# A change to a kernel

A Trainium2 kernel in raw Bass. Each change is traced through the code before it is run; then its result is given, and at the end why.

## The inputs

From the reference program:

~~~python
D_MODEL = 1024
BATCH = 1
SEQ = 512
DEPTH = 2
PLE_DIM = 256
Q_BLOCK = 128
RNN_WIDTH = 512
RNN_BLOCKS = 8
CONV_WIDTH = 4
LRU_C = 8.0
DSA_HEADS = 8
DSA_HEAD_DIM = 64
IDX_HEADS = 4
IDX_DIM = 64
DSA_TOPK_MAX = 256
MLA_HEADS = 16
MLA_Q_LORA = 512
MLA_KV_LORA = 256
MLA_NOPE = 64
MLA_ROPE = 32
MLA_V = 64
ROPE_BASE = 10000.0
D_FF = 4 * D_MODEL
DN_ALPHA = (2 * DEPTH) ** 0.25
DN_BETA = (8 * DEPTH) ** -0.25
LN_EPS = 1e-5
RMS_EPS = 1e-6
N_EVEN = (DEPTH + 1) // 2
N_ODD = DEPTH // 2
EVEN_SPLITS = (RNN_WIDTH, RNN_WIDTH, DSA_HEADS * DSA_HEAD_DIM, DSA_HEAD_DIM, DSA_HEAD_DIM,
               IDX_HEADS * IDX_DIM, IDX_DIM, IDX_HEADS)
EVEN_IN = sum(EVEN_SPLITS)
EVEN_MIX = RNN_WIDTH + DSA_HEADS * DSA_HEAD_DIM
MLA_DOWN = MLA_Q_LORA + MLA_KV_LORA + MLA_ROPE
MLA_MIX = MLA_HEADS * MLA_V
CTX_LEN = 256
GRID_W = 64
BLOCK = 128
WINDOW = 128
EPS = 1e-6
N_MOD = 6
D_FF_2 = 4 * D_MODEL
A_HEADS = 4
A_HEAD_DIM = D_MODEL // 8
A_WIDTH = A_HEADS * A_HEAD_DIM
B_HEADS = 8
def setup_inputs(seed=0):
    out = dict(first_inputs(seed))
    for name, value in second_inputs(seed + 1).items():
        if name != "x":
            out[name + "_2"] = value
    return out
def setup_inputs(seed=0):
    import zlib
    import numpy as np
    out = dict(_drawn_inputs(seed))
    spreads = {}
    factors = {'hy_conv_b': 6.707,
     'hy_ga_b': 8.0,
     'hy_gx_b': 8.0,
     'mla_q_norm': 8.0,
     'mla_kv_norm': 8.0,
     'norm1_g_2': 3.348,
     'mlstm_norm_g_2': 8.0,
     'swa_q_norm_g_2': 8.0,
     'swa_k_norm_g_2': 8.0,
     'swa_sink_2': 8.0,
     'c_q_norm_g_2': 8.0,
     'c_k_norm_g_2': 8.0}
    for name, (base, spread) in spreads.items():
        noise = np.random.default_rng([zlib.crc32(name.encode()), seed]).standard_normal(out[name].shape)
        drawn = base * np.exp(spread * noise) if base else spread * noise
        out[name] = __import__('jax').numpy.asarray(drawn.astype(out[name].dtype))
    for name, factor in factors.items():
        out[name] = (out[name] * factor).astype(out[name].dtype)
    return out
~~~

## The kernel

This version passes the check below. Parts that the changes do not touch are left out, as marked.

~~~python
from contextlib import ExitStack
import concourse.bass as bass
from concourse import mybir
F32 = mybir.dt.float32
ALU = mybir.AluOpType
ACT = mybir.ActivationFunctionType
AX = mybir.AxisListType
P = 128
D = 1024
KD = D // P
LAT, CTX = 512, 256
TOK = LAT + CTX
LT, CT = LAT // P, CTX // P
ALPHA = (2 * 2) ** 0.25
LN_EPS, RMS_EPS = 1e-5, 1e-6
NEG = -1e30
TAKEN = -3e38
RNN = 512
RC = RNN // P
DSA_H, DSA_D, TOPK = 8, 64, 128
IDX_H, IDX_D = 4, 64
MLA_H, NOPE, ROPE, MLA_V = 16, 64, 32, 64
QL, KVL = 512, 256
A_H = 4
B_H, B_KV, B_D = 8, 2, 64
C_H, C_KV = 8, 2
N_MOD = 6
FF = 4 * D
GROUPS = 4
CW = 512
NW = 2
WORK = 30200
CONST_SIZES = [("ident", P), ("ones", P), ("ones64", P), ("rot64", P), ("rot128", P), ("after", P), ("before", P),
               ("dist", LAT), ("pick", 4 * P), ("cosB", LAT), ("sinB", LAT), ("cosC", LAT), ("sinC", LAT),
               ("cosM", LAT), ("sinM", LAT), ("eps", 2)]
CONST = {}
# ... lines 37 to 40 left out
NCONST = _at
ROW_SIZES = [("ln1_g", 16), ("ln1_b", 16), ("ln2_g", 16), ("ln2_b", 16), ("conv_w", 16), ("conv_b", 4), ("ga_b", 4),
# ... lines 43 to 45 left out
ROW = {}
# ... lines 47 to 50 left out
NROW = _at
assert ROW["norm1"] == P and NROW == 2 * P
PLAN_A = [("hy_xr", 4), ("hy_yr", 4), ("hy_q", 4), ("hy_ki", 4), ("hy_v", 1), ("hy_gate", 8), ("idx", 6),
          ("dsa", 4 * DSA_H), ("hy_out", 8), ("ln_m0", 1), ("ln_v0", 1), ("ple_g0", 8), ("ple_p0", 8), ("mlp0", 64),
          ("ln_m1", 1), ("ln_v1", 1),
          ("mla_cq", 4), ("mla_kv", 2), ("mla_kr", 1), ("mla_s", 2), ("uq", 12), ("ukv", 16),
          ("mla", 4 * MLA_H), ("mla_out", 8), ("ln_m2", 1), ("ln_v2", 1), ("ple_g1", 8), ("ple_p1", 8),
          ("mlp1", 64), ("ln_m3", 1), ("ln_v3", 1),
          ("ada", 24),
          ("rms0", 1), ("ab_q", 4), ("ab_k", 4), ("ab_v", 6), ("ab_o", 4), ("ab_qb", 4), ("ab_kb", 2), ("ab_vb", 1),
          ("ab_g", 4), ("ab_n", 6), ("ab_r", 6), ("carry", 1), ("lstm", 48), ("swa", LT * B_H), ("swc", CT * B_H),
          ("ab_out", 8), ("rms1", 1), ("mlp2", 64),
          ("rms2", 1), ("c_q", 8), ("c_k", 2), ("c_v", 2), ("c_n", 10), ("c_r", 10), ("cat", LT * C_H), ("c_out", 8),
          ("rms3", 1), ("mlp3", 64)]
PLAN_B = [("load", 17), ("dsa", 4 * DSA_H), ("dsa_o", 4), ("mla", 4 * MLA_H), ("mla_o", 8), ("ka", 6), ("cols", 1),
          ("lstm", 48), ("hs", 8), ("swa", 6 * B_H), ("swa_o", 4), ("swc", CT * B_H), ("swc_o", 4),
          ("cat", 2 * LT * C_H), ("cat_o", 8), ("out", 8)]
def bases(plan):
    at, base = 0, {}
    for name, n in plan:
        base[name] = at
        at += n
    return base
BASE_A, BASE_B = bases(PLAN_A), bases(PLAN_B)
def build(nc, d, consts, out):
    with ExitStack() as ctx:
        def sb(name, shape):
            return ctx.enter_context(nc.sbuf_tensor(name, shape, F32))
        def sem(name):
            return ctx.enter_context(nc.semaphore(name))
# ... lines 81 to 85 left out
        mod = sb("mod", [P, 2, N_MOD * KD, 2])
        wbuf = sb("wbuf", [P, NW, 8, CW])
        work = sb("work", [P, WORK])
        psA = ctx.enter_context(nc.psum_tensor("psA", [P, 2, 1024], F32))
        psB = ctx.enter_context(nc.psum_tensor("psB", [P, 2, 512], F32))
        psO = ctx.enter_context(nc.psum_tensor("psO", [P, 1024], F32))
        C = {name: const[:, a:b] for name, (a, b) in CONST.items()}
        ident, ones = C["ident"], C["ones"]
        eps_ln, eps_rms = C["eps"][:, 0:1], C["eps"][:, 1:2]
        def vec(name, j):
            return vecT[:, ROW[name] + j:ROW[name] + j + 1]
        cursor = [0]
        def area(*shape, at=None):
            if at is not None:
                cursor[0] = at
            n = 1
            for s in shape:
                n *= s
            v = work[:, cursor[0]:cursor[0] + n]
            cursor[0] += n
            assert cursor[0] <= WORK, cursor[0]
            if len(shape) == 2:
                return v.rearrange("p (a b) -> p a b", b=shape[1])
            if len(shape) == 3:
                return v.rearrange("p (a b c) -> p a b c", b=shape[1], c=shape[2])
            if len(shape) == 4:
                return v.rearrange("p (a b c e) -> p a b c e", b=shape[1], c=shape[2], e=shape[3])
            return v
        xn, cn, pn, rows = area(LT, D, at=0), area(CT, D), area(2, LT, 256), area(2, P)
        hT, acc, gT = area(KD, TOK, at=0), area(KD, TOK), area(KD, TOK)
        nrm, rstd = area(TOK), area(TOK)
        xpad = area(RC, LAT + 3, at=0)
        xc, yg, qT = area(RC, LAT), area(RC, LAT), area(RC, LAT)
        kT, iqT, ikT, vN, iw = area(LAT), area(2, LAT), area(LAT), area(LT, DSA_D), area(LT, IDX_H)
        gr, gi, t2, mixT0 = area(RC, LAT), area(RC, LAT), area(RC, LAT), area(KD, LAT)
        isc, relu, pens = area(LAT), area(2, LAT), area(4, LAT)
        prob0, turn0, biasb = area(2, LAT), area(LAT), area(2, LAT)
        gw = area(2, RC, P)
        on0 = gr
        lru = area(RC, LAT, at=0)
        qf, kf, vM = area(MLA_H, LAT, at=0), area(MLA_H, LAT), area(LT, MLA_H * MLA_V)
        cqT, ckvT, sq1, rs1 = area(4, LAT), area(2, LAT), area(4, LAT), area(2, LAT)
        rt, krt = area(2, LAT), area(2, LAT)
        on1 = area(LT, D, at=2 * MLA_H * LAT + LT * D)
        prob1, turn1 = area(2, LAT), area(LAT)
        mixT1 = area(KD, LAT, at=0)
        mixT2 = area(KD, TOK, at=0)
        qkb = area(6, TOK)
        vb = area(6, P)
        stage2 = cursor[0]
        qaT, kaT, kaN = area(A_H, TOK), area(A_H, TOK), area(6, A_H * P)
# ... lines 137 to 139 left out
        hs = area(6, A_H, P, at=late)
        R0, R1, R2, R3 = area(2, TOK, at=0), area(2, TOK), area(2, TOK), area(2, TOK)
        sqb, rsb, rtb = area(TOK, at=0), area(TOK), area(LAT)
        Cn = area(2, A_H, P + 1, at=0)
        lw = area(2, 4, P + 1)
        row_out = [R1, gF, R2, R0, R3]
        prob2, turn2 = area(2, 640, at=stage2), area(2, 512)
        on2 = area(LT, 512)
        mixT3 = area(KD, LAT, at=0)
        qC = area(KD, LAT, at=KD * TOK)
        kC, vC = area(C_KV, TOK), area(6, 256)
        sqc, rsc, rtc = area(TOK), area(TOK), area(LAT)
        prob3, turn3, on3 = area(2, TOK), area(2, 512), area(LT, D)
        const_in, rows_in, x_in, p_in, bias_in = (sem(n) for n in
                                                 ("const_in", "rows_in", "x_in", "p_in", "bias_in"))
        gates_in = sem("gates_in")
        a_ready, a_free = [sem(f"a_ready{i}") for i in range(2)], [sem(f"a_free{i}") for i in range(2)]
        b_ready, b_free = [sem(f"b_ready{i}") for i in range(2)], [sem(f"b_free{i}") for i in range(2)]
        w_landed = [sem(f"w_landed{i}") for i in range(NW)]
# ... lines 159 to 161 left out
        S = {n: sem(n) for n in (
# ... lines 163 to 166 left out
        def A(stage, j):
            n = BASE_A[stage] + j
            return n % 2, n // 2
        def B(stage, j):
            n = BASE_B[stage] + j
            return n % 2, n // 2
        def get_a(eng, stage, j, more=0):
            s, c = A(stage, j)
            eng.wait_ge(a_ready[s], more + (c + 1))
            return psA[:, s, :], a_free[s]
        def get_b(eng, stage, j):
            s, c = B(stage, j)
            eng.wait_ge(b_ready[s], c + 1)
            return psB[:, s, :], b_free[s]
        def emptied(eng, stage, j):
            s, c = A(stage, j)
            eng.wait_ge(a_free[s], c + 1)
        def turned(eng, stage, j):
            s, c = B(stage, j)
            eng.wait_ge(b_free[s], c + 1)
        met = {}
        def meet(eng):
            met[eng.engine] = met.get(eng.engine, 0) + 1
            eng.drain().then_inc(stage_over, 1)
            eng.wait_ge(stage_over, 4 * met[eng.engine])
        def tile_cols(w, a, b, kt=KD):
            return w[:, a:b].rearrange("(k p) c -> p k c", p=P), kt, b - a
        chunks = []
        def chunk(stage, last, *copies):
            slot, pairs = wbuf[:, len(chunks) % NW], []
            for col, src, kt, cols, *pitch in copies:
                if isinstance(cols, int):
                    pairs.append((slot[:, 0:kt, col:col + cols], src))
                else:
                    pitch = pitch[0] if pitch else cols[1]
                    for k in range(kt):
                        dst = slot[:, k, :].rearrange("p (h c) -> p h c", c=pitch)
                        h0, c0 = col // pitch, col % pitch
                        pairs.append((dst[:, h0:h0 + cols[0], c0:c0 + cols[1]], src[:, k]))
            chunks.append((stage, last, pairs))
        def mlp_chunks(name):
            for n in range(4 * GROUPS):
                chunks.append((name, (name, 16 * (n // 4) + 4 * (n % 4) + 3), None))
# ... lines 210 to 216 left out
        def out_chunks(stage, w):
            for c in range(2):
                chunk(stage, (stage, 4 * c + 3), (0, *tile_cols(w, c * 512, c * 512 + 512)))
        def ple_chunks(l):
            for c in range(2):
                chunk(f"ple{l}", (f"ple_g{l}", 4 * c + 3), (0, *tile_cols(d["ple_w_gate"][l], c * 512, c * 512 + 512)))
            for c in range(2):
                chunk(f"ple{l}", (f"ple_p{l}", 4 * c + 3),
                      (0, *tile_cols(d["ple_w_proj"][l], c * 512, c * 512 + 512, 2)))
        out_chunks("hy_out", d["hy_w_out"][0])
        ple_chunks(0)
        mlp_chunks("mlp0")
        w = d["mla_w_down"][0]
        chunk("mla", ("mla_cq", 3), (0, *tile_cols(w, 0, 512)))
        chunk("mla", ("mla_kr", 0), (0, *tile_cols(w, 512, 800)), (288, *tile_cols(w, 784, 800)),
              (304, *tile_cols(w, 768, 784)))
        w = d["mla_w_uq"][0]
        def head_cols(w, kt, h0, width, a, b):
            v = w.rearrange("(k p) (h c) -> p k h c", p=P, c=width)[:, :, h0:h0 + 4, a:b]
            return v, kt, (4, b - a)
        for c in range(4):
            chunk("uq", ("uq", 3 * c + 2), (0, *head_cols(w, 4, 4 * c, 96, 0, 64)),
                  (256, *head_cols(w, 4, 4 * c, 96, 64, 96)), (384, *head_cols(w, 4, 4 * c, 96, 80, 96), 32),
                  (400, *head_cols(w, 4, 4 * c, 96, 64, 80), 32))
        w = d["mla_w_ukv"][0]
        for c in range(4):
            chunk("ukv", ("ukv", 4 * c + 3), (0, *head_cols(w, 2, 4 * c, 128, 0, 64)),
                  (256, *head_cols(w, 2, 4 * c, 128, 64, 128)))
        out_chunks("mla_out", d["mla_w_out"][0])
        ple_chunks(1)
        mlp_chunks("mlp1")
        for l in range(2):
            for c in range(12):
                chunk("ada", ("ada", 12 * l + c), (0, *tile_cols(d["ada_w_2"][l], c * 512, c * 512 + 512)))
        w = d["ab_w_in_2"][0]
        for c, name in enumerate(("ab_q", "ab_k", "ab_v", "ab_o")):
            chunk("ab", (name, 5 if name == "ab_v" else 3), (0, *tile_cols(w, c * 512, c * 512 + 512)))
        chunk("ab", ("ab_qb", 3), (0, *tile_cols(w, 2064, 2576)))
        chunk("ab", ("ab_g", 3), (0, *tile_cols(w, 2576, 2640)), (64, *tile_cols(w, 2576, 2640)),
              (128, *tile_cols(w, 2640, 2704)), (192, *tile_cols(w, 2640, 2704)),
# ... lines 257 to 265 left out
        first_chunk, landed = {}, []
        count = [0] * NW
        for n, (stage, _, copies) in enumerate(chunks):
# ... lines 269 to 271 left out
        MLP = {"mlp0": (d["mlp_w1"][0], d["mlp_w2"][0]), "mlp1": (d["mlp_w1"][1], d["mlp_w2"][1]),
               "mlp2": (d["mlp_w1_2"][0], d["mlp_w2_2"][0]), "mlp3": (d["mlp_w1_2"][1], d["mlp_w2_2"][1])}
        def weights(pe, stage, j, more=0):
            n = first_chunk[stage] + j
            pe.wait_ge(w_landed[n % NW], more + landed[n])
            return wbuf[:, n % NW]
        def dsa_logits(qt, h):
            r = slice(64 * (h % 2), 64 * (h % 2) + 64)
            return [(0, (qt + 1) * P, [(qT[r, h // 2, qt * P:qt * P + P], kT[r, 0:(qt + 1) * P])])]
        def mla_logits(qt, h):
            r = slice(0, NOPE + ROPE)
            return [(0, (qt + 1) * P, [(qf[r, h, qt * P:qt * P + P], kf[r, h, 0:(qt + 1) * P])])]
        def window(qt):
            return list(range(max(qt - 1, 0), min(qt + 2, LT)))
        def swa_logits(qt, h, lat=True):
            r = slice(64 * (h % 2), 64 * (h % 2) + 64)
            kv = 4 + h // (B_H // B_KV)
            q = qkb[r, h // 2, (0 if lat else LAT) + qt * P:(0 if lat else LAT) + qt * P + P]
            parts = [(0, CTX, [(q, qkb[r, kv, LAT:TOK])])]
            if lat:
                for i, b in enumerate(window(qt)):
                    parts.append((CTX + i * P, CTX + i * P + P, [(q, qkb[r, kv, b * P:b * P + P])]))
            return parts
        def swa_masks(qt, h):
            m = []
            for i, b in enumerate(window(qt)):
                if b != qt:
                    m.append((CTX + i * P, CTX + i * P + P, C["after"] if b < qt else C["before"]))
            return m
        def cat_logits(qt, h):
            q, kv = qC[:, h, qt * P:qt * P + P], h // (C_H // C_KV)
            return [(0, LAT, [(q, kC[:, kv, 0:LAT])]), (LAT, TOK, [(q, kC[:, kv, LAT:TOK])])]
        def swa_v(lat):
            def v(qt, kb, h):
                t = LT + kb if kb < CT else window(qt)[kb - CT]
                kv = h // (B_H // B_KV)
                return vb[:, t, kv * B_D:kv * B_D + B_D]
            return v
        diag = C["before"]
        ATT = {
            "dsa": dict(H=DSA_H, QT=LT, dv=DSA_D, nkb=lambda qt: qt + 1, logits=dsa_logits,
                        masks=lambda qt, h: [(0, (qt + 1) * P, biasb[:, h % 2, 0:(qt + 1) * P])],
                        v=lambda qt, kb, h: vN[:, kb, :], prob=prob0, turn=turn0, onat=on0, sink=False),
            "mla": dict(H=MLA_H, QT=LT, dv=MLA_V, nkb=lambda qt: qt + 1, logits=mla_logits,
                        masks=lambda qt, h: [(qt * P, qt * P + P, diag)],
                        v=lambda qt, kb, h: vM[:, kb, h * MLA_V:h * MLA_V + MLA_V], prob=prob1, turn=turn1, onat=on1,
                        sink=False),
            "swa": dict(H=B_H, QT=LT, dv=B_D, nkb=lambda qt: CT + len(window(qt)), logits=swa_logits, masks=swa_masks,
                        v=swa_v(True), prob=prob2, turn=turn2.rearrange("p a b -> p (a b)"), onat=on2, sink=True),
            "swc": dict(H=B_H, QT=CT, dv=B_D, nkb=lambda qt: CT, logits=lambda qt, h: swa_logits(qt, h, False),
                        masks=lambda qt, h: [], v=swa_v(False), prob=prob2,
                        turn=turn2.rearrange("p a b -> p (a b)"), onat=on2, sink=True),
            "cat": dict(H=C_H, QT=LT, dv=P, nkb=lambda qt: 6, logits=cat_logits, masks=lambda qt, h: [],
                        v=lambda qt, kb, h: vC[:, kb, (h // 4) * P:(h // 4) * P + P], prob=prob3,
                        turn=turn3.rearrange("p a b -> p (a b)"), onat=on3, sink=False),
        }
        n_o = {"dsa": 0, "mla": 4, "swa": 8, "swc": 12, "cat": 14}
        nmax, rsum, rinv, sink, sarg = small[:, 0:64], small[:, 64:128], small[:, 128:192], small[:, 192:200], small[:, 200:232]
        sp4, lz, ls, ls2, lacc = (small[:, 232 + 4 * i:236 + 4 * i] for i in range(5))
        m8 = small[:, 252:260]
        silu = small[:, 260:276]
# ... lines 333 to 338 left out
        crow = small[0:4, 614:626].rearrange("p (a b) -> p a b", b=6)
        den = small[:, 626:628]
        nsink = small[:, 630:638]
        bq8, cq8 = small[:, 638:639], small[:, 639:640]
        ln_squares = [KD * i for i in range(4)]
        rms_squares = [4 * KD + KD * i for i in range(4)]
        def turned_groups(name, qt):
            n = ATT[name]["nkb"](qt)
            return [range(g, min(g + 4, n)) for g in range(0, n, 4)]
        def units(name):
            s, at, r = ATT[name], 0, []
            for qt in range(s["QT"]):
                for h in range(s["H"]):
                    r.append((len(r), qt, h, at))
                    at += len(turned_groups(name, qt))
            return r
        def rows_of(ap):
            return ap.rearrange("(c p) -> c p", p=P)
        ROW_SRC = [("ln1_g", 0, rows_of(d["ln1_g"][0])), ("ln1_g", 8, rows_of(d["ln1_g"][1])),
# ... lines 358 to 370 left out
        ROWS_IN = 16 * (len(ROW_SRC) + 4)
        GATES_IN = 16 * 4
        BIAS_IN = 16 * 5
        LSTM_ORDER = [[4, 5, 0, 1, 2, 3], [5, 4, 3, 2, 1, 0]]
# ... lines 375 to 378 left out
            def used(n, more=0):
                if n >= NW:
                    s, c = A(*chunks[n - NW][1])
                    sp.wait_ge(a_ready[s], more + (c + 1))
# ... lines 383 to 393 left out
                def group(i, n0, more):
                    for c in range(4):
                        if c < 2:
                            src = w1[:, :, bass.ds(i * 1024 + c * CW, CW)]
                        else:
                            src = w2[bass.ds(i * 1024, 1024), (c - 2) * CW:(c - 1) * CW].rearrange("(k p) c -> p k c", p=P)
                        used(n0 + c, more)
                        sp.dma_start(wbuf[:, (n0 + c) % NW, :, :], src).then_inc(w_landed[(n0 + c) % NW], 16)
# ... lines 402 to 409 left out
        def _(pe):
            def product(stage, j, parts, more=0):
                s, c = A(stage, j)
                if c > 0:
                    pe.wait_ge(a_free[s], more + c)
                for a, b, pairs in parts:
                    m = 1
                    for e in pairs[0][0].shape[1:]:
                        m *= e
                    for i, (l, r) in enumerate(pairs):
                        ins = pe.matmul(psA[0:m, s, a:b], l, r, start=(i == 0), stop=(i == len(pairs) - 1))
                ins.then_inc(a_ready[s], 1)
            def turn(stage, j, parts):
                s, c = B(stage, j)
                if c > 0:
                    pe.wait_ge(b_free[s], c)
                for col, src in parts:
                    k, m = src.shape[0], src.shape[1]
                    ins = pe.transpose(psB[0:m, s, col:col + k], src, ident[0:k, 0:k])
                ins.then_inc(b_ready[s], 1)
            def features(w, col, rhs, n, kt=KD, m=P):
                return [(a, b, [(w[:, k, col:col + m], rhs[:, k, a:b]) for k in range(kt)])
                        for a, b in ((0, min(n, 512)), (512, n)) if b > a]
            def tokens(w, a, b, lhs, t, at, kt=KD):
                return (at, at + b - a, [(lhs[:, k, t * P:t * P + P], w[:, k, a:b]) for k in range(kt)])
            def linear(stage, chunk_stage, c0, rhs, n, nchunks=2, kt=KD):
                for c in range(nchunks):
                    w = weights(pe, chunk_stage, c0 + c)
                    for m in range(4):
                        product(stage, 4 * c + m, features(w, m * P, rhs, n, kt))
            def attention(name):
                s = ATT[name]
                us = units(name)
                def tail(u, qt, h, b0):
                    emptied(pe, name, u)
                    for g, kbs in enumerate(turned_groups(name, qt)):
                        turn(name, b0 + g, [((kb - kbs[0]) * P, s["prob"][:, u % 2, kb * P:kb * P + P]) for kb in kbs])
                    for g in range(len(turned_groups(name, qt))):
                        turned(pe, name, b0 + g)
                    n = n_o[name] + qt
                    if h == 0 and n > 0:
                        pe.wait_ge(o_free, n)
                    nkb = s["nkb"](qt)
                    for kb in range(nkb):
                        ins = pe.matmul(psO[:, h * s["dv"]:(h + 1) * s["dv"]], s["turn"][:, kb * P:kb * P + P],
                                        s["v"](qt, kb, h), start=(kb == 0), stop=(kb == nkb - 1))
                    if h == s["H"] - 1:
                        ins.then_inc(o_ready, 1)
                for u, qt, h, b0 in us:
                    product(name, u, s["logits"](qt, h))
                    if u >= 1:
                        tail(*us[u - 1])
                tail(*us[-1])
                pe.wait_ge(S["onat_set"], n_o[name] + s["QT"])
                width = s["H"] * s["dv"] // P
                for t in range(width):
                    turn(name + "_o", t, [(qt * P, s["onat"][:, qt, t * P:t * P + P]) for qt in range(s["QT"])])
            def layer_norm(i, x, n=LAT):
                product(f"ln_m{i}", 0, [(0, n, [(ones, x[:, k, 0:n]) for k in range(KD)])])
                pe.wait_ge(S["squared"], ln_squares[i] + KD)
                product(f"ln_v{i}", 0, [(0, n, [(ones, gT[:, k, 0:n]) for k in range(KD)])])
            def rms(i, n):
                pe.wait_ge(S["squared"], rms_squares[i] + KD)
                product(f"rms{i}", 0, [(a, b, [(ones, gT[:, k, a:b]) for k in range(KD)])
                                       for a, b in ((0, 512), (512, n)) if b > a])
            def mlp(name, index, n):
                with pe.Fori(0, GROUPS) as i:
                    for c in range(2):
                        w = weights(pe, name, c, i * 32)
                        for m in range(4):
                            product(name, 4 * c + m, features(w, m * P, hT, n), i * 8)
                    pe.wait_ge(S["hidden_set"], i * 8 + (32 * index + 8))
                    for c in range(2):
                        w = weights(pe, name, 2 + c, i * 32)
                        for m in range(4):
                            product(name, 8 + 4 * c + m, features(w, m * P, gT, n), i * 8)
            def ple(l):
                linear(f"ple_g{l}", f"ple{l}", 0, hT, LAT)
                linear(f"ple_p{l}", f"ple{l}", 2, pT[:, l], LAT, kt=2)
# ... lines 489 to 566 left out
            meet(pe)
            ple(1)
            meet(pe)
            mlp("mlp1", 1, LAT)
            meet(pe)
            layer_norm(3, acc)
            meet(pe)
            for l in range(2):
                for c in range(12):
                    w = weights(pe, "ada", 12 * l + c)
                    product("ada", 12 * l + c, [
                        (2 * m, 2 * m + 2, [(w[:, k, m * P:m * P + P], silu[:, 2 * k:2 * k + 2]) for k in range(KD)])
                        for m in range(4)])
            meet(pe)
            rms(0, TOK)
            meet(pe)
            linear("ab_q", "ab", 0, hT, TOK, 1)
            linear("ab_k", "ab", 1, hT, TOK, 1)
            w = weights(pe, "ab", 2)
# ... lines 586 to 611 left out
            def lstm_out(u):
                j, dr, h = lstm_units[u]
                t = LSTM_ORDER[dr][j]
                pe.wait_ge(S["score_set"], u + 1)
                pe.wait_ge(S["kw_set"], u + 1)
                s, c = B("lstm", u)
                pe.wait_ge(b_free[s], c)
                pe.matmul(psB[:, s, 0:P + 1], lw[:, u % 2, 1, 0:P], vaN[:, t, h, :], start=True, stop=True)
                pe.matmul(psB[:, s, 256:256 + P + 1], lw[:, u % 2, 2, 0:P], vaN[:, t, h, :],
                          start=True, stop=True).then_inc(b_ready[s], 1)
# ... lines 622 to 677 left out
        def _(act):
            def f(out, in_, func, **kw):
                return nc.scalar.activation(out, in_, func, **kw)
# ... lines 681 to 693 left out
            for dst, g in ((bI[:, 0:1], 0), (bI[:, 1:2], 2), (bF[:, 0:1], 1), (bF[:, 1:2], 3)):
                act.dma_start(dst, gb[g]).then_inc(bias_in, 16)
            act.dma_start(sink, d["swa_sink_2"][0:1, :].to_broadcast([P, B_H])).then_inc(bias_in, 16)
            meet(act)
            def attention(name, dst):
                s = ATT[name]
                us = units(name)
                def evacuate(u, qt, h, b0):
                    for g, kbs in enumerate(turned_groups(name, qt)):
                        ps, free = get_b(act, name, b0 + g)
                        f(s["turn"][:, kbs[0] * P:(kbs[-1] + 1) * P], ps[:, 0:len(kbs) * P], ACT.Copy).then_inc(free, 1)
                for u, qt, h, b0 in us:
                    c, n = qt * s["H"] + h, s["nkb"](qt) * P
                    act.wait_ge(S[name + "_max"], u + 1)
                    if s["sink"]:
                        f(sarg[:, c:c + 1], sink[:, h:h + 1], ACT.Exp, bias=nmax[:, c:c + 1])
                    slot, _ = A(name, u)
                    f(s["prob"][:, u % 2, 0:n], psA[:, slot, 0:n], ACT.Exp, bias=nmax[:, c:c + 1],
                      accum_out=rsum[:, c:c + 1]).then_inc(a_free[slot], 1)
                    if u >= 1:
                        evacuate(*us[u - 1])
                evacuate(*us[-1])
                for t in range(s["H"] * s["dv"] // P):
                    ps, free = get_b(act, name + "_o", t)
                    f(dst(t), ps[:, 0:s["QT"] * P], ACT.Copy).then_inc(free, 1)
            def root(stage, j, dst, n, width, eps, cols=None):
                ps, free = get_a(act, stage, j)
                f(dst, ps[:, 0:n], ACT.Sqrt, scale=1.0 / width, bias=eps).then_inc(free, 1)
            def layer_norm(i, x, n=LAT):
                for k in range(KD):
                    act.wait_ge(S["centered"], KD * i + k + 1)
                    f(gT[:, k, 0:n], x[:, k, 0:n], ACT.Square).then_inc(S["squared"], 1)
                root(f"ln_v{i}", 0, rstd[:, 0:n], n, D, eps_ln)
            def rms(i, n):
                for k in range(KD):
                    f(gT[:, k, 0:n], xT[:, k, 0:n], ACT.Square).then_inc(S["squared"], 1)
                root(f"rms{i}", 0, rstd[:, 0:n], n, D, eps_rms)
            def ple(l):
                for j in range(KD):
                    ps, free = get_a(act, f"ple_g{l}", j)
                    f(gT[:, j, 0:LAT], ps[:, 0:LAT], ACT.Sigmoid).then_inc(free, 1)
            def mlp(name, n):
                with act.Fori(0, GROUPS) as i:
                    for j in range(8):
                        ps, free = get_a(act, name, j, i * 8)
                        f(gT[:, j, 0:n], ps[:, 0:n], ACT.Relu).then_inc(free, 1)
                        act.drain()
                        f(gT[:, j, 0:n], gT[:, j, 0:n], ACT.Square).then_inc(S["hidden_set"], 1)
# ... lines 742 to 799 left out
            for c in range(4):
                for m in range(2):
                    ps, free = get_a(act, "uq", 3 * c + m)
                    h = 4 * c + 2 * m
                    f(qf[0:64, h, :], ps[0:64, 0:LAT], ACT.Copy, scale=scale)
                    f(qf[0:64, h + 1, :], ps[64:128, 0:LAT], ACT.Copy, scale=scale).then_inc(free, 1)
                act.wait_ge(S["rot_set"], c + 1)
                for e in range(4):
                    ins = f(qf[64:96, 4 * c + e, :], rt[32 * e:32 * e + 32, 0, :], ACT.Copy, scale=scale)
                ins.then_inc(S["rot_used"], 1)
            for c in range(4):
                for m in range(2):
                    ps, free = get_a(act, "ukv", 4 * c + m)
                    h = 4 * c + 2 * m
                    f(kf[0:64, h, :], ps[0:64, 0:LAT], ACT.Copy)
                    f(kf[0:64, h + 1, :], ps[64:128, 0:LAT], ACT.Copy).then_inc(free, 1)
            meet(act)
            attention("mla", lambda t: mixT1[:, t, :])
# ... lines 818 to 820 left out
            meet(act)
            ple(1)
            meet(act)
            mlp("mlp1", LAT)
            meet(act)
            layer_norm(3, acc)
            meet(act)
            meet(act)
            rms(0, TOK)
            meet(act)
            for m in range(4):
                ps, free = get_a(act, "ab_q", m)
                f(qaT[:, m, :], ps[:, 0:TOK], ACT.Copy).then_inc(free, 1)
            for m in range(4):
                ps, free = get_a(act, "ab_k", m)
                f(kaT[:, m, :], ps[:, 0:TOK], ACT.Copy, scale=P ** -0.5).then_inc(free, 1)
            for m in range(4):
                ps, free = get_a(act, "ab_o", m)
# ... lines 839 to 849 left out
            for t in range(6):
                ps, free = get_b(act, "ka", t)
                f(kaN[:, t, :], ps[:, 0:512], ACT.Copy).then_inc(free, 1)
            def head_norms(stage, first, n, tile, sq, rs, width, cols):
                for m in range(n):
                    if m >= 1:
                        act.wait_ge(S["rope_raw"], first + m)
                    f(sq[:, 0:cols(m)], tile(m), ACT.Square).then_inc(S["head_sq"], 1)
                    root(stage, m, rs[:, 0:cols(m)], cols(m), width, eps_rms)
# ... lines 859 to 954 left out
        def _(v):
# ... lines 956 to 972 left out
            def attention(name):
                s = ATT[name]
                def finish(qt):
                    n = n_o[name] + qt
                    H, dv = s["H"], s["dv"]
                    c = slice(qt * H, qt * H + H)
                    v.wait_ge(o_ready, n + 1)
                    if s["sink"]:
                        tt(rsum[:, c], rsum[:, c], sarg[:, c], ALU.add)
                        v.drain()
                    nc.vector.reciprocal(rinv[:, c], rsum[:, c])
                    v.drain()
                    for h in range(H):
                        ins = ts(s["onat"][:, qt, h * dv:h * dv + dv], psO[:, h * dv:h * dv + dv],
                                 rinv[:, qt * H + h:qt * H + h + 1], None, ALU.mult)
                    ins.then_inc(o_free, 1)
                    v.drain().then_inc(S["onat_set"], 1)
                for u, qt, h, _ in units(name):
                    c, n = qt * s["H"] + h, s["nkb"](qt) * P
                    ps, _ = get_a(v, name, u)
                    if name == "dsa":
                        v.wait_ge(S["bias_set"], u + 1)
                    ins = None
                    for a, b, m in s["masks"](qt, h):
                        ins = tt(ps[:, a:b], ps[:, a:b], m, ALU.add)
                    if ins is not None:
                        if name == "dsa":
                            ins.then_inc(S["bias_used"], 1)
                        v.drain()
                    ins = nc.vector.tensor_reduce(nmax[:, c:c + 1], ps[:, 0:n], AX.X, ALU.max, negate=True)
                    if s["sink"]:
                        v.drain()
                        ins = tt(nmax[:, c:c + 1], nmax[:, c:c + 1], nsink[:, h:h + 1], ALU.min)
                    ins.then_inc(S[name + "_max"], 1)
                    if h == 0 and qt > 0:
                        finish(qt - 1)
                finish(s["QT"] - 1)
            def layer_norm(i, x, gain, bias, j0, dst, n=LAT):
                ps, free = get_a(v, f"ln_m{i}", 0)
                ts(nrm[:, 0:n], ps[:, 0:n], 1.0 / D, None, ALU.mult).then_inc(free, 1)
                v.drain()
                for k in range(KD):
                    tt(x[:, k, 0:n], x[:, k, 0:n], nrm[:, 0:n], ALU.subtract).then_inc(S["centered"], 1)
                emptied(v, f"ln_v{i}", 0)
                nc.vector.reciprocal(rstd[:, 0:n], rstd[:, 0:n])
                v.drain()
                for k in range(KD):
                    stt(dst[:, k, 0:n], x[:, k, 0:n], vec(gain, j0 + k), rstd[:, 0:n], ALU.mult, ALU.mult)
                v.drain()
                for k in range(KD):
                    ts(dst[:, k, 0:n], dst[:, k, 0:n], vec(bias, j0 + k), None, ALU.add)
            def rms(i, layer, norm, first, n):
                for k in range(KD):
                    ts(aff[:, k, :], mod[:, layer, (first + 1) * KD + k, :], 1.0, vec(norm, 8 * layer + k),
                       ALU.add, ALU.mult)
                emptied(v, f"rms{i}", 0)
                nc.vector.reciprocal(rstd[:, 0:n], rstd[:, 0:n])
                v.drain()
                spans = [(0, LAT, 0)] + ([(LAT, n, 1)] if n > LAT else [])
                for k in range(KD):
                    for a, b, e in spans:
                        stt(hT[:, k, a:b], xT[:, k, a:b], aff[:, k, e:e + 1], rstd[:, a:b], ALU.mult, ALU.mult)
                v.drain()
                for k in range(KD):
                    for a, b, e in spans:
                        ts(hT[:, k, a:b], hT[:, k, a:b], mod[:, layer, first * KD + k, e:e + 1], None, ALU.add)
            def residual(stage):
                for m in range(KD):
                    ps, free = get_a(v, stage, m)
                    stt(xT[:, m, 0:LAT], xT[:, m, 0:LAT], ALPHA, ps[:, 0:LAT], ALU.mult, ALU.add).then_inc(free, 1)
            def gated(stage, layer, n):
                spans = [(0, LAT, 0)] + ([(LAT, n, 1)] if n > LAT else [])
                for m in range(KD):
                    ps, free = get_a(v, stage, m)
                    for a, b, e in spans:
                        ins = stt(xT[:, m, a:b], ps[:, a:b], mod[:, layer, 2 * KD + m, e:e + 1], xT[:, m, a:b],
                                  ALU.mult, ALU.add)
                    ins.then_inc(free, 1)
            def ple(l):
                emptied(v, f"ple_g{l}", 7)
                for j in range(KD):
                    ps, free = get_a(v, f"ple_p{l}", j)
                    tt(acc[:, j, 0:LAT], gT[:, j, 0:LAT], ps[:, 0:LAT], ALU.mult).then_inc(free, 1)
                v.drain()
                for j in range(KD):
                    stt(acc[:, j, 0:LAT], hT[:, j, 0:LAT], ALPHA, acc[:, j, 0:LAT], ALU.mult, ALU.add)
            def mlp(name, n):
                with v.Fori(0, GROUPS) as i:
                    for j in range(8):
                        ps, free = get_a(v, name, 8 + j, i * 8)
                        tt(acc[:, j, 0:n], acc[:, j, 0:n], ps[:, 0:n], ALU.add).then_inc(free, 1)
                    v.drain()
            def mlp_residual(layer, n):
                v.drain()
                for k in range(KD):
                    for a, b, e in [(0, LAT, 0)] + ([(LAT, n, 1)] if n > LAT else []):
                        stt(xT[:, k, a:b], acc[:, k, a:b], mod[:, layer, 5 * KD + k, e:e + 1], xT[:, k, a:b],
                            ALU.mult, ALU.add)
# ... lines 1071 to 1201 left out
            ple(1)
            meet(v)
            mlp("mlp1", LAT)
            meet(v)
            layer_norm(3, acc, "ln2_g", "ln2_b", 8, xT)
            meet(v)
            for l in range(2):
                for c in range(12):
                    ps, free = get_a(v, "ada", 12 * l + c)
                    for m in range(4):
                        ins = ts(mod[:, l, 4 * c + m, :], ps[:, 2 * m:2 * m + 2], vec("ada_b", 48 * l + 4 * c + m),
                                 None, ALU.add)
                    ins.then_inc(free, 1)
            meet(v)
            rms(0, 0, "norm1", 0, TOK)
            meet(v)
            nc.vector.memset(vaN[:, :, :, P:P + 1], 1.0)
            for t in range(6):
                ps, free = get_a(v, "ab_v", t)
                nc.vector.tensor_copy(vaN[:, t, :, 0:P], ps[:, 0:512].rearrange("p (h c) -> p h c", h=A_H)).then_inc(free, 1)
# ... lines 1222 to 1226 left out
            meet(v)
            def head_norms(norm_stage, rope_stage, first, n, tile, rs, tmp, gain, cos, sin):
                for m in range(n):
                    emptied(v, norm_stage, m)
# ... lines 1231 to 1288 left out
            def lstm_score(u):
                j, dr, h = lstm_units[u]
                ps, free = get_a(v, "lstm", u)
                v.wait_ge(S["exp_arg"], u + 1)
                if u >= 2:
                    s, c = B("lstm", u - 2)
                    v.wait_ge(b_ready[s], c + 1)
                tt(lw[:, u % 2, 1, 0:P], ps[:, 0:P], lw[:, u % 2, 0, 0:P], ALU.mult).then_inc(S["score_set"], 1)
                t = LSTM_ORDER[dr][j]
                ts(lw[:, u % 2, 3, :], ps[:, 512:512 + P + 1], gcol[:, 0, 6 * dr + t, h:h + 1], None,
                   ALU.mult).then_inc(free, 1)
# ... lines 1300 to 1372 left out
                    ps, free = get_b(v, "out", 2 * t + e)
                    nc.vector.tensor_copy(xn[:, t, 512 * e:512 * e + 512], ps).then_inc(free, 1)
            v.drain().then_inc(out_set, 1)
            meet(v)
        assert len(set(met.values())) == 1, met
LRU_HALF = 8.0 / 2
PRE_LSTM, POST_LSTM = 20, 16
def host_constants():
    import numpy as np
    c = np.zeros((P, NCONST), np.float32)
    def put(name, a):
        lo, hi = CONST[name]
        c[:a.shape[0], lo:hi] = a
    i = np.arange(P)
    put("ident", np.eye(P))
    put("ones", np.ones((P, P)))
    put("ones64", (i[:, None] // 64 == i[None] // 64) * 1.0)
    for name, w in (("rot64", 64), ("rot128", 128)):
        r = np.zeros((P, P))
        for o in range(P):
            b, e = o // w * w, o % w
            if e < w // 2:
                r[b + e + w // 2, o] = -1
            else:
                r[b + e - w // 2, o] = 1
        put(name, r)
    put("after", np.where(i[:, None] <= i[None], 0.0, NEG))
    put("before", np.where(i[:, None] >= i[None], 0.0, NEG))
    put("dist", (LAT - P + i[:, None] - np.arange(LAT)[None]) * 1.0)
    pick = np.zeros((4, 4, P))
    for h in range(4):
        pick[h, h] = 1
    put("pick", pick.reshape(4, 4 * P))
    f = np.float32
    def axial(dim):
        rows = LAT // 64
        row = np.repeat(np.arange(rows), 64).astype(f)
        col = np.tile(np.arange(64), rows).astype(f)
        n = dim // 4
        inv = f(10000.0) ** (-np.arange(n, dtype=f) / f(n))
        ang = np.concatenate([row[:, None] * inv, col[:, None] * inv], -1)
        return np.cos(ang).T, np.sin(ang).T
    for name, dim in (("B", 64), ("C", 128)):
        cs, sn = axial(dim)
        put("cos" + name, np.tile(cs, (P // (dim // 2), 1)))
        put("sin" + name, np.tile(sn, (P // (dim // 2), 1)))
    freq = f(10000.0) ** (-np.arange(0, ROPE, 2, dtype=f) / f(ROPE))
    ang = (np.arange(LAT, dtype=f)[:, None] * freq[None]).T
    cs, sn = np.cos(ang), np.sin(ang)
    put("cosM", np.tile(np.concatenate([cs, cs]), (4, 1)))
    put("sinM", np.tile(np.concatenate([-sn, sn]), (4, 1)))
    put("eps", np.tile(np.array([[LN_EPS, RMS_EPS]]), (P, 1)))
    return c
_INS = ["x", "p", "ln1_g", "ln1_b", "ln2_g", "ln2_b", "mlp_w1", "mlp_w2", "ple_w_proj", "ple_w_gate", "hy_w_in",
# ... lines 1427 to 1431 left out
def kernel(**inputs):
# ... lines 1433 to 1438 left out
    for name in _INS:
        a = _np.ascontiguousarray(inputs[name])
        arrays[f"in_{name}_dram"] = a
        args[name] = nc.dram_tensor(f"in_{name}_dram", a.shape, _mybir.dt.from_np(a.dtype), kind="ExternalInput").ap()
    c = host_constants()
    arrays["shape_constants_dram"] = c
    consts = nc.dram_tensor("shape_constants_dram", c.shape, _mybir.dt.float32, kind="ExternalInput").ap()
    out = nc.dram_tensor("out_0_dram", (1, LAT, D), _mybir.dt.float32, kind="ExternalOutput").ap()
# ... lines 1447 to 1450 left out
~~~

## The check

Each version is built for the chip and then run in the instruction-level simulator with its race detector on. The run must end, and the outputs must be finite and agree with the reference within bounds. A version can fail by a data race, a semaphore race, a deadlock, NaN or inf, wrong values, a read of memory that it has not written, or a refusal by the build. The simulator fills memory that was never written with NaN and refuses most reads of bytes that still belong to an earlier tile. The race detector takes semaphore waits and drains, with what follows from them, as order. Queue order serves between TensorE's matmuls and transposes, except in the row-tile case below; on another engine it does not order a compute instruction's write after an earlier compute instruction's read, whatever the distance. It also counts as data races, when nothing orders them, two engines on one PSUM bank and 32-partition quadrant, reads included; two matmuls from different row tiles of one tiling mode into one bank and quadrant; and two Pool instructions in which different Q7 cores both read or both write the same 16 partitions, the cores being counted from each operand's start partition. A wait on an engine's compute instruction covers its earlier compute instructions. Most reads of SBUF or PSUM bytes last written under another tensor's name are refused, padding included.

## Change 1, to the kernel above

~~~diff
--- before.py
+++ after.py
@@ -56,7 +56,6 @@
           ("mla_cq", 4), ("mla_kv", 2), ("mla_kr", 1), ("mla_s", 2), ("uq", 12), ("ukv", 16),
           ("mla", 4 * MLA_H), ("mla_out", 8), ("ln_m2", 1), ("ln_v2", 1), ("ple_g1", 8), ("ple_p1", 8),
           ("mlp1", 64), ("ln_m3", 1), ("ln_v3", 1),
-          ("ada", 24),
           ("rms0", 1), ("ab_q", 4), ("ab_k", 4), ("ab_v", 6), ("ab_o", 4), ("ab_qb", 4), ("ab_kb", 2), ("ab_vb", 1),
           ("ab_g", 4), ("ab_n", 6), ("ab_r", 6), ("carry", 1), ("lstm", 48), ("swa", LT * B_H), ("swc", CT * B_H),
           ("ab_out", 8), ("rms1", 1), ("mlp2", 64),
@@ -119,7 +118,7 @@
         kT, iqT, ikT, vN, iw = area(LAT), area(2, LAT), area(LAT), area(LT, DSA_D), area(LT, IDX_H)
         gr, gi, t2, mixT0 = area(RC, LAT), area(RC, LAT), area(RC, LAT), area(KD, LAT)
         isc, relu, pens = area(LAT), area(2, LAT), area(4, LAT)
-        prob0, turn0, biasb = area(2, LAT), area(LAT), area(2, LAT)
+        prob0, turn0, biasb = area(2, LAT), area(2, LAT), area(2, LAT)
         gw = area(2, RC, P)
         on0 = gr
         lru = area(RC, LAT, at=0)
@@ -127,7 +126,7 @@
         cqT, ckvT, sq1, rs1 = area(4, LAT), area(2, LAT), area(4, LAT), area(2, LAT)
         rt, krt = area(2, LAT), area(2, LAT)
         on1 = area(LT, D, at=2 * MLA_H * LAT + LT * D)
-        prob1, turn1 = area(2, LAT), area(LAT)
+        prob1, turn1 = area(2, LAT), area(2, LAT)
         mixT1 = area(KD, LAT, at=0)
         mixT2 = area(KD, TOK, at=0)
         qkb = area(6, TOK)
@@ -143,13 +142,13 @@
         Cn = area(2, A_H, P + 1, at=0)
         lw = area(2, 4, P + 1)
         row_out = [R1, gF, R2, R0, R3]
-        prob2, turn2 = area(2, 640, at=stage2), area(2, 512)
+        prob2, turn2 = area(2, 640, at=stage2), area(2, 640)
         on2 = area(LT, 512)
         mixT3 = area(KD, LAT, at=0)
         qC = area(KD, LAT, at=KD * TOK)
         kC, vC = area(C_KV, TOK), area(6, 256)
         sqc, rsc, rtc = area(TOK), area(TOK), area(LAT)
-        prob3, turn3, on3 = area(2, TOK), area(2, 512), area(LT, D)
+        prob3, turn3, on3 = area(2, TOK), area(2, TOK), area(LT, D)
         const_in, rows_in, x_in, p_in, bias_in = (sem(n) for n in
                                                  ("const_in", "rows_in", "x_in", "p_in", "bias_in"))
         gates_in = sem("gates_in")
@@ -223,6 +222,11 @@
             for c in range(2):
                 chunk(f"ple{l}", (f"ple_p{l}", 4 * c + 3),
                       (0, *tile_cols(d["ple_w_proj"][l], c * 512, c * 512 + 512, 2)))
+        def ada_chunks(stage, first, n):
+            for c in range(first, first + n):
+                l, a = c // 12, c % 12 * CW
+                chunk("ada", (stage, 4 * (c - first) + 3), (0, *tile_cols(d["ada_w_2"][l], a, a + CW)))
+        ada_chunks("dsa", 0, LT * DSA_H // 4)
         out_chunks("hy_out", d["hy_w_out"][0])
         ple_chunks(0)
         mlp_chunks("mlp0")
@@ -242,12 +246,10 @@
         for c in range(4):
             chunk("ukv", ("ukv", 4 * c + 3), (0, *head_cols(w, 2, 4 * c, 128, 0, 64)),
                   (256, *head_cols(w, 2, 4 * c, 128, 64, 128)))
+        ada_chunks("mla", LT * DSA_H // 4, LT * MLA_H // 4)
         out_chunks("mla_out", d["mla_w_out"][0])
         ple_chunks(1)
         mlp_chunks("mlp1")
-        for l in range(2):
-            for c in range(12):
-                chunk("ada", ("ada", 12 * l + c), (0, *tile_cols(d["ada_w_2"][l], c * 512, c * 512 + 512)))
         w = d["ab_w_in_2"][0]
         for c, name in enumerate(("ab_q", "ab_k", "ab_v", "ab_o")):
             chunk("ab", (name, 5 if name == "ab_v" else 3), (0, *tile_cols(w, c * 512, c * 512 + 512)))
@@ -317,13 +319,13 @@
                         v=lambda qt, kb, h: vM[:, kb, h * MLA_V:h * MLA_V + MLA_V], prob=prob1, turn=turn1, onat=on1,
                         sink=False),
             "swa": dict(H=B_H, QT=LT, dv=B_D, nkb=lambda qt: CT + len(window(qt)), logits=swa_logits, masks=swa_masks,
-                        v=swa_v(True), prob=prob2, turn=turn2.rearrange("p a b -> p (a b)"), onat=on2, sink=True),
+                        v=swa_v(True), prob=prob2, turn=turn2, onat=on2, sink=True),
             "swc": dict(H=B_H, QT=CT, dv=B_D, nkb=lambda qt: CT, logits=lambda qt, h: swa_logits(qt, h, False),
                         masks=lambda qt, h: [], v=swa_v(False), prob=prob2,
-                        turn=turn2.rearrange("p a b -> p (a b)"), onat=on2, sink=True),
+                        turn=turn2, onat=on2, sink=True),
             "cat": dict(H=C_H, QT=LT, dv=P, nkb=lambda qt: 6, logits=cat_logits, masks=lambda qt, h: [],
                         v=lambda qt, kb, h: vC[:, kb, (h // 4) * P:(h // 4) * P + P], prob=prob3,
-                        turn=turn3.rearrange("p a b -> p (a b)"), onat=on3, sink=False),
+                        turn=turn3, onat=on3, sink=False),
         }
         n_o = {"dsa": 0, "mla": 4, "swa": 8, "swc": 12, "cat": 14}
         nmax, rsum, rinv, sink, sarg = small[:, 0:64], small[:, 64:128], small[:, 128:192], small[:, 192:200], small[:, 200:232]
@@ -342,6 +344,7 @@
         bq8, cq8 = small[:, 638:639], small[:, 639:640]
         ln_squares = [KD * i for i in range(4)]
         rms_squares = [4 * KD + KD * i for i in range(4)]
+        ADA_FIRST = {"dsa": 0, "mla": LT * DSA_H}
         def turned_groups(name, qt):
             n = ATT[name]["nkb"](qt)
             return [range(g, min(g + 4, n)) for g in range(0, n, 4)]
@@ -440,10 +443,16 @@
             def attention(name):
                 s = ATT[name]
                 us = units(name)
-                def tail(u, qt, h, b0):
+                def modulation(u):
+                    m = ADA_FIRST[name] + u
+                    w = wbuf[:, (first_chunk["ada"] + m // 4) % NW] if m % 4 else weights(pe, "ada", m // 4)
+                    a = m % 4 * P
+                    return [(512, 514, [(w[:, k, a:a + P], silu[:, 2 * k:2 * k + 2]) for k in range(KD)])]
+                def turn_probs(u, qt, h, b0):
                     emptied(pe, name, u)
                     for g, kbs in enumerate(turned_groups(name, qt)):
                         turn(name, b0 + g, [((kb - kbs[0]) * P, s["prob"][:, u % 2, kb * P:kb * P + P]) for kb in kbs])
+                def weigh_values(u, qt, h, b0):
                     for g in range(len(turned_groups(name, qt))):
                         turned(pe, name, b0 + g)
                     n = n_o[name] + qt
@@ -451,15 +460,18 @@
                         pe.wait_ge(o_free, n)
                     nkb = s["nkb"](qt)
                     for kb in range(nkb):
-                        ins = pe.matmul(psO[:, h * s["dv"]:(h + 1) * s["dv"]], s["turn"][:, kb * P:kb * P + P],
+                        ins = pe.matmul(psO[:, h * s["dv"]:(h + 1) * s["dv"]], s["turn"][:, u % 2, kb * P:kb * P + P],
                                         s["v"](qt, kb, h), start=(kb == 0), stop=(kb == nkb - 1))
                     if h == s["H"] - 1:
                         ins.then_inc(o_ready, 1)
-                for u, qt, h, b0 in us:
-                    product(name, u, s["logits"](qt, h))
-                    if u >= 1:
-                        tail(*us[u - 1])
-                tail(*us[-1])
+                for step in range(len(us) + 2):
+                    if step < len(us):
+                        u, qt, h, _ = us[step]
+                        product(name, u, s["logits"](qt, h) + (modulation(u) if name in ADA_FIRST else []))
+                    if 0 <= step - 1 < len(us):
+                        turn_probs(*us[step - 1])
+                    if step >= 2:
+                        weigh_values(*us[step - 2])
                 pe.wait_ge(S["onat_set"], n_o[name] + s["QT"])
                 width = s["H"] * s["dv"] // P
                 for t in range(width):
@@ -571,13 +583,6 @@
             meet(pe)
             layer_norm(3, acc)
             meet(pe)
-            for l in range(2):
-                for c in range(12):
-                    w = weights(pe, "ada", 12 * l + c)
-                    product("ada", 12 * l + c, [
-                        (2 * m, 2 * m + 2, [(w[:, k, m * P:m * P + P], silu[:, 2 * k:2 * k + 2]) for k in range(KD)])
-                        for m in range(4)])
-            meet(pe)
             rms(0, TOK)
             meet(pe)
             linear("ab_q", "ab", 0, hT, TOK, 1)
@@ -701,7 +706,7 @@
                 def evacuate(u, qt, h, b0):
                     for g, kbs in enumerate(turned_groups(name, qt)):
                         ps, free = get_b(act, name, b0 + g)
-                        f(s["turn"][:, kbs[0] * P:(kbs[-1] + 1) * P], ps[:, 0:len(kbs) * P], ACT.Copy).then_inc(free, 1)
+                        f(s["turn"][:, u % 2, kbs[0] * P:(kbs[-1] + 1) * P], ps[:, 0:len(kbs) * P], ACT.Copy).then_inc(free, 1)
                 for u, qt, h, b0 in us:
                     c, n = qt * s["H"] + h, s["nkb"](qt) * P
                     act.wait_ge(S[name + "_max"], u + 1)
@@ -825,7 +830,6 @@
             meet(act)
             layer_norm(3, acc)
             meet(act)
-            meet(act)
             rms(0, TOK)
             meet(act)
             for m in range(4):
@@ -992,6 +996,9 @@
                     ps, _ = get_a(v, name, u)
                     if name == "dsa":
                         v.wait_ge(S["bias_set"], u + 1)
+                    if name in ADA_FIRST:
+                        m = ADA_FIRST[name] + u
+                        ts(mod[:, m // 48, m % 48, :], ps[:, 512:514], vec("ada_b", m), None, ALU.add)
                     ins = None
                     for a, b, m in s["masks"](qt, h):
                         ins = tt(ps[:, a:b], ps[:, a:b], m, ALU.add)
@@ -1004,7 +1011,7 @@
                         v.drain()
                         ins = tt(nmax[:, c:c + 1], nmax[:, c:c + 1], nsink[:, h:h + 1], ALU.min)
                     ins.then_inc(S[name + "_max"], 1)
-                    if h == 0 and qt > 0:
+                    if h == 1 and qt > 0:
                         finish(qt - 1)
                 finish(s["QT"] - 1)
             def layer_norm(i, x, gain, bias, j0, dst, n=LAT):
@@ -1205,14 +1212,6 @@
             meet(v)
             layer_norm(3, acc, "ln2_g", "ln2_b", 8, xT)
             meet(v)
-            for l in range(2):
-                for c in range(12):
-                    ps, free = get_a(v, "ada", 12 * l + c)
-                    for m in range(4):
-                        ins = ts(mod[:, l, 4 * c + m, :], ps[:, 2 * m:2 * m + 2], vec("ada_b", 48 * l + 4 * c + m),
-                                 None, ALU.add)
-                    ins.then_inc(free, 1)
-            meet(v)
             rms(0, 0, "norm1", 0, TOK)
             meet(v)
             nc.vector.memset(vaN[:, :, :, P:P + 1], 1.0)
@@ -1376,7 +1375,7 @@
             meet(v)
         assert len(set(met.values())) == 1, met
 LRU_HALF = 8.0 / 2
-PRE_LSTM, POST_LSTM = 20, 16
+PRE_LSTM, POST_LSTM = 19, 16
 def host_constants():
     import numpy as np
     c = np.zeros((P, NCONST), np.float32)
~~~

### Trace

1. Hunks in order.
   - `PLAN_A` loses `("ada", 24)`.
   - `turn0`, `turn1`, `turn2` and `turn3` become two-slot areas.
   - `ada_chunks` puts 8 weight chunks before `hy_out` and 16 before `mla_out`, and the old 24 after `mlp1` go.
   - The `ATT` entries take the new `turn` views, and `ADA_FIRST` is added.
   - PE attention gains `modulation` into psA columns 512:514, and its tail splits into `turn_probs` and `weigh_values`.
   - The ada blocks and one `meet` go on PE, ACT and Vector.
   - ACT evacuates into `turn[:, u % 2]`.
   - Vector writes `mod` inside attention, and `finish` moves to `h == 1`.
   - `PRE_LSTM` goes from 20 to 19.

2. Slot parity. Removing 24 ada products takes 12 uses from each psA slot, and `BASE_A` recomputes every later count. Both chunk insertions are even (8 and 16), so wbuf parity holds for `mlp` and the rest. The total stays 24. Closed.

3. Space.
   - First layer: xpad 2060, then 6144, 2320, 6144, 4096, 3584, then prob0/turn0/biasb 3072 and gw 1024. This gives 28444 of `WORK` 30200.
   - MLA: on1 is 20480:24576, prob1 ends at 25600 and turn1 at 26624. The new half of turn1 lies on `rs1`, whose use ends before the `meet` ahead of attention.
   - stage2 is 11520; prob2 ends at 12800, turn2 at 14080 and on2 at 16128, inside the old `qaT`/`kaT` range (11520 to 17664).
   - The last group reaches 22528. swa needs up to five key blocks, 640 columns, and cat needs 768; both fit.

4. Is turn slot `u % 2` overwritten while PE still reads it? ACT evacuates unit u after `get_b` of u, which is incremented by `turn_probs(u)` at step u+1. PE issues `weigh_values(u-2)`, the earlier reader of that slot, at step u, before those transposes. A wait on PE's increment covers it, since the skill page on PSUM says matmuls complete in program order. Unit 2: the reader of unit 0 runs at step 2, and the transposes of unit 2 run at step 3. Closed.

5. Is prob slot `u % 2` safe? ACT writes unit 2 after `dsa_max` reaches 3, which follows product 2 at step 2. `turn_probs(0)` was at step 1. For the last unit, steps len and len+1 run `turn_probs` and both remaining `weigh_values` calls, and ACT's closing `evacuate(*us[-1])` supplies the copy. Closed.

6. Can moving `finish` to `h == 1` deadlock? Take dsa qt=1, unit 8 (h=0).
   - PE at step 9 issues product 9, transposes of 8 and weighing of 7, which raises `o_ready`. None of these needs `finish(0)`.
   - Vector does the max of 9, then `finish(0)`, raising `o_free`.
   - PE at step 10 needs `emptied` for 9, which needs only the max of 9, and then waits on `o_free` before weighing 8. No cycle.
   - The row sums read by `finish` were written before the transposes PE waited for.

7. psA banks. A slot has 1024 fp32, two banks. dsa and mla logits use 0:512, and modulation uses 512:514 in the next bank, so its `start=True` does not clear the logits' bits. Modulation always has K=128, so row tiles do not mix in that bank. Vector reads 512:514 before the instruction that raises `_max`. ACT waits on that and raises `a_free`, so PE's next write is ordered after the read. Closed.

8. `mod` indices. m runs 0 to 31 in dsa and 32 to 95 in mla, and `m // 48, m % 48` matches the removed `l, 4 * c + m`. The mask loop rebinds `m` only after its use. The write of `silu` is in lines left out; the removed blocks contained none, so its time cannot be judged. `PRE_LSTM` falls by one along with one meet on each printed engine.

9. dsa weights. `weights(pe, "ada", m // 4)` for m = 0, 4, ..., 28 gives n = F to F+7, where F = `first_chunk["ada"]`. The eight chunks are adjacent, and SP reuses a slot after product 4(c-first)+3, which includes the modulation. This matches if F is the first index.

10. mla weights. `ADA_FIRST["mla"]` is 32, so unit 0 has m = 32 and j = 8, and `n = first_chunk[stage] + j` gives F+8. Is chunk F+8 the ninth ada chunk? Between the two `ada_chunks` calls stand hy_out 2, ple0 4, mlp0 16, mla 2, uq 4 and ukv 4, which is 32 chunks. F+8 is hy_out's first chunk; the ninth ada chunk is F+40. Both calls pass the one stage name `"ada"`.

11. What does that change? 32 is even, so `n % NW` picks the right wbuf slot. The wait is `landed[F+8]`, though. Each slot takes 16 chunks out of 32, so the needed value is 256 higher (16 increments of 16). PE passed larger values for that slot in ukv, whose last chunk there is F+38. The wait at u=0 is therefore already met and orders nothing after the DMA of F+40.

12. Does another line order that DMA? SP issues it after `used` sees the product using F+38, and only `w_landed` reports its landing. The printed `meet` counts four engine drains; PE passed no wait on F+40's completion, and none of the attention waits (`a_free`, `b_free`, `o_free`) comes from the DMA. The same holds at u=4 (F+41), at a middle trip u=32 (j=16, wait F+16, needed F+48) and at the last u=60 (j=23, wait F+23, needed F+55). From F+42 on, the refill is issued once product 3 has finished, and PE reads the slot at unit 8 without waiting for it to land. `modulation` for m % 4 != 0 has no wait at all.

13. Lines 269 to 271, where `first_chunk` is set, are left out. Calls such as `weights(pe, "ab", 2)` need the first index of a run. One value cannot serve both runs of `"ada"`: if it were the second run's start, dsa would await chunks that SP cannot load before dsa ends, a hang. The name `setdefault`-like first occurrence is the plainer reading, and gives step 11.

14. Weighing. The pipelining, PSUM placement and space all close. The unordered wbuf read in mla attention stands on every schedule under the first-occurrence reading. The race detector should report the DMA write of wbuf against the modulation matmul before any stale `mod` value reaches the output comparison. Wrong values would be its later symptom, and a hang the outcome of the less likely reading. The forecast is a data race.

Verdict before the run: it fails with a data race (chance of passing: 4 in 100).

### Result

The version failed with a data race.

~~~text
RaceCondition: Single-core race (core 0)
READ(wbuf) without proper synchronization with prior op WRITE(wbuf) that updates w_landed1 to 1008, but this READ only waited on w_landed1 >= 992. The prior op is SDMA packets on HWDGE queue of SP (qSPDynamicHW) engines 0,1,2,3,4,5,6,7,8,9,10,11,12,13,14,15 (#124 on engine 0).
Prior Instruction I-239 :  SP DMACopy wait:S[a_ready1]>=94 out=[dt.float32@wbuf_set+4096:[[8192, 128], [512, 8], [1, 512]]] in=[dt.float32@in_ada_w_2_dram_set+4096:[[6144, 128], [786432, 8], [1, 512]]] queue=qSPDynamicHW mode=Copy oob_is_err=True cce_op=AluOpType.bypass single_packet=False ant_dge_precooked=True  update:S[w_landed1]+=16
Current Instruction I-2044 :  PE Matmult out=[dt.float32@psA_set+512:[[2048, 128], [1, 2]]] in=[dt.float32@small_set+260:[[660, 128], [1, 2]], dt.float32@wbuf_set+4096:[[8192, 128], [1, 128]]] start_tensor_calc=True stop_tensor_calc=False tile_size=(128, 128) tile_position=(0, 0) 
~~~

## Trying a fix

Steps 10 to 12 found this. The write is chunk F+40 (column 4096, slot 1), which takes w_landed1 to 1008; PE's highest wait was 992, for F+38. Step 11's figure of 256 ignores chunks with several DMAs. Each run needs its own stage name.

~~~diff
--- before.py
+++ after.py
@@ -226,5 +226,5 @@
             for c in range(first, first + n):
                 l, a = c // 12, c % 12 * CW
-                chunk("ada", (stage, 4 * (c - first) + 3), (0, *tile_cols(d["ada_w_2"][l], a, a + CW)))
+                chunk("ada_" + stage, (stage, 4 * (c - first) + 3), (0, *tile_cols(d["ada_w_2"][l], a, a + CW)))
         ada_chunks("dsa", 0, LT * DSA_H // 4)
         out_chunks("hy_out", d["hy_w_out"][0])
@@ -446,5 +446,6 @@
                 def modulation(u):
                     m = ADA_FIRST[name] + u
-                    w = wbuf[:, (first_chunk["ada"] + m // 4) % NW] if m % 4 else weights(pe, "ada", m // 4)
+                    run = "ada_" + name
+                    w = wbuf[:, (first_chunk[run] + u // 4) % NW] if u % 4 else weights(pe, run, u // 4)
                     a = m % 4 * P
                     return [(512, 514, [(w[:, k, a:a + P], silu[:, 2 * k:2 * k + 2]) for k in range(KD)])]
~~~

Unit 0 of mla now waits for F+40's own landed value, 1008, and later groups for theirs; both ADA_FIRST values are multiples of 4, so u // 4 counts chunks within a run. Chunk order, slots and DMAs stay the same. The left-out line likely records a first index per stage name. What remains is a use of the name "ada" in left-out lines, or a later fault in swa, cat or the meets that the race hid. Chance of passing: 88 in 100.

The patched version passed the check.

The pass confirms that the modulation weights of the mla run are read only after their own DMA, and that no second fault lay behind the race; the patched version was not run on a chip. The patch cures the fault: it renames the stage and indexes within each run, with a wait at every fourth unit for the landing of the chunk that it reads. The two hunks are one change and were tested together. No other printed place has the slip.

## Why change 1 failed

A read of `wbuf` is ordered after its chunk's DMAs by a wait for at least the total that the semaphore reaches once they have all landed; a wait on that semaphore for a smaller total does not order the read after all of them. The rule is in the code's `landed` counts and in the message. A chip would be exposed too: the Trainium skill's DMA page says that data has landed only once the full increment has arrived, so PE could multiply stale `ukv` weights. Before the change, the `ada` chunks formed one contiguous run, so first index plus offset was right.

The trace in hindsight. Steps 10 to 12 decided it, with the right cause. Step 11 is false where it says "the needed value is 256 higher (16 increments of 16)". A chunk can hold several DMAs, each adding 16: after F+8 the slot takes ple0 2, mlp0 8, mla 1, uq 32, ukv 8 and F+40 itself 1, which is 52 DMAs or 832. So `landed[F+8]` is 176 against 1008, and the conclusion stands. Step 13 rested on left-out lines and guessed the first-occurrence reading; the message supports it, since dsa ended and mla's read was reached. The doubt in step 8 on when `silu` is written is settled in the simulator by the pass of the patched version. The trace named no second fault, and the run showed none.

To carry over. When a run of prefetched chunks under one stage name is split in two with others between, check that first index plus offset still reaches the right chunk's landing count; matching slot parity hides the error.
